# A change to a kernel

A Trainium2 kernel in raw Bass. Each change is traced through the code before it is run; then its result is given, and at the end why.

## The inputs

From the reference program:

~~~python
D_MODEL = 1024
BATCH = 1
SEQ = 512
DEPTH = 2
BLOCK = 128
RET_HEADS = 4
RET_DIM = 128
SB_HEADS = 8
SB_DIM = 64
DIFF_HEADS = 8
DIFF_DIM = 64
REL_BUCKETS = 32
REL_MAX_DIST = 128
D_FF = 2816
CONV_W = 3
ALPHA = (2 * DEPTH) ** 0.25
BETA = (8 * DEPTH) ** -0.25
LN_EPS = 1e-5
ROPE_BASE = 10000.0
RET_W = RET_HEADS * RET_DIM
SB_W = SB_HEADS * SB_DIM
EVEN_IN = 4 * RET_W + 3 * SB_W
EVEN_SPLITS = [RET_W, 2 * RET_W, 3 * RET_W, 4 * RET_W, 4 * RET_W + SB_W, 4 * RET_W + 2 * SB_W]
DIFF_W = DIFF_HEADS * 2 * DIFF_DIM
ODD_IN = 3 * DIFF_W
N_EVEN = (DEPTH + 1) // 2
N_ODD = DEPTH // 2
DEPTH_2 = 1
MEM_LEN = 256
EPS = 1e-6
SSD_INNER = 2 * D_MODEL
SSD_HEAD_DIM = 64
SSD_HEADS = SSD_INNER // SSD_HEAD_DIM
SSD_GROUPS = 4
SSD_HPG = SSD_HEADS // SSD_GROUPS
SSD_STATE = 128
SSD_CONV = 5
SSD_CHUNK = 128
SSD_XBC = SSD_INNER + 2 * SSD_GROUPS * SSD_STATE
ATTN_HEAD_DIM = 64
ATTN_Q_HEADS = D_MODEL // ATTN_HEAD_DIM
ATTN_KV_HEADS = 4
ATTN_WINDOW = 128
ATTN_BLOCK = 128
def setup_inputs(seed=0):
    out = dict(first_inputs(seed))
    for name, value in second_inputs(seed + 1).items():
        if name != "x":
            out[name + "_2"] = value
    return out
def setup_inputs(seed=0):
    import zlib
    import numpy as np
    out = dict(_drawn_inputs(seed))
    spreads = {}
    factors = {'lam_q1': 8.0,
     'lam_q2': 2.918,
     'lam_k2': 4.496,
     'subln_g': 8.0,
     'conv_b': 4.76,
     'norm_mix_g_2': 3.53,
     'conv_b_2': 3.3,
     'ssd_norm_g_2': 5.574,
     'attn_sink_2': 64.0,
     'norm_xattn_g_2': 8.0,
     'norm_mem_g_2': 8.0,
     'norm_ffn_g_2': 4.266,
     'norm_final_g_2': 8.058,
     'd_skip_2': 8.0}
    for name, (base, spread) in spreads.items():
        noise = np.random.default_rng([zlib.crc32(name.encode()), seed]).standard_normal(out[name].shape)
        drawn = base * np.exp(spread * noise) if base else spread * noise
        out[name] = __import__('jax').numpy.asarray(drawn.astype(out[name].dtype))
    for name, factor in factors.items():
        out[name] = (out[name] * factor).astype(out[name].dtype)
    return out
~~~

## The kernel

This version passes the check below. Parts that the changes do not touch are left out, as marked.

~~~python
import math
from contextlib import ExitStack
import numpy as np
import concourse.bass as bass
from concourse import mybir
F32 = mybir.dt.float32
F32R = mybir.dt.float32r
ALU = mybir.AluOpType
ACT = mybir.ActivationFunctionType
AX_X = mybir.AxisListType.X
ds = bass.ds
P = 128
S = 512
# ... lines 14 to 20 left out
SSD_TILES, GROUPS = 16, 4
# ... lines 22 to 63 left out
XH, XL = 0, 8
BIG = 16
RES = 60
# ... lines 67 to 74 left out
        first = n.start if isinstance(n, slice) else n
# ... lines 76 to 80 left out
    def at(self, first, offset, lo=0, hi=S):
# ... lines 82 to 101 left out
        self.bank, self.in_bank = bank, n
class PsBank:
    def __init__(self, ps, b):
        self.ps, self.b = ps, b
# ... lines 106 to 121 left out
def build(nc, dram, out):
    ctx = ExitStack()
    with ctx:
# ... lines 125 to 128 left out
        A = Slots(place("big", BIG, RES - BIG, F32), place("res_tmp", RES, N_SLOTS - RES, F32))
        AR = Slots(place("x_split", XH, BIG, F32R), place("big_r", BIG, RES - BIG, F32R))
# ... lines 131 to 137 left out
        ps = ctx.enter_context(nc.psum_tensor("ps", [P, 6, S], F32))
# ... lines 139 to 200 left out
        def ev(name):
            name = SHARED.get(name, (name, 0))[0]
            if name not in s:
                s[name] = sem(name)
            return s[name]
# ... lines 206 to 219 left out
        def load_unit(sp, u, wait=True):
# ... lines 221 to 232 left out
        def split_lo(dve, u):
# ... lines 234 to 236 left out
            dve.tensor_tensor(w_lo[:, u.slot], w_raw[:, u.slot], w_hi[:, u.slot].bitcast(F32),
                              ALU.subtract).then_inc(lo_done, 1)
        def product_tile(pe, u, t, hi, lo, blocks=(8,), n=S, ready=None):
# ... lines 240 to 242 left out
            for m in blocks:
                pe.wait_ge(lo_done, u.count + 1)
                for b in range(m):
# ... lines 246 to 249 left out
                    for w, x in ((wh, hi), (wh, lo), (wl, hi)):
                        for h in parts:
                            mm = pe.matmul(a[:, h], w, AR[:, x + k, h], start=(k == 0 and w is wh and x == hi and h.start == 0),
# ... lines 253 to 262 left out
        def half_tile(pe, u, t, hi, lo, blocks, h, start=True, free=True, done=False, tail=False,
# ... lines 264 to 268 left out
            for n, m in enumerate(blocks):
                pe.wait_ge(lo_done, u.count + 1)
                for b in range(m):
# ... lines 272 to 275 left out
                    for w, x in ((wh, hi), (wh, lo), (wl, hi)):
                        mm = pe.matmul(a[:, cols], w, AR[:, x + k, cols], start=(start and k == 0 and w is wh and x == hi),
# ... lines 278 to 355 left out
        def ln_hi_act(act, c, h, b, k):
            act.wait_ge(ev("ln_scaled"), KD * (LN_HALF[c] + h) + k + 1)
            act.activation(AR[:, XH + k, half(h)], A[:, RES + k, half(h)], ACT.Identity,
# ... lines 359 to 367 left out
        def ln_lo_dve(dve, c, h, b, k):
            dve.wait_ge(ev("x_hi"), KD * (LN_HALF[c] + h) + KD + k + 1)
            dve.scalar_tensor_tensor(AR[:, XL + k, half(h)], A[:, RES + k, half(h)], col(b, k),
                                     AR[:, XH + k, half(h)].bitcast(F32), ALU.add, ALU.subtract).then_inc(ev("x_lo"), 1)
# ... lines 372 to 464 left out
        def input_act(act):
            for k in range(KD):
                act.wait_ge(ev("x_t"), nth("x_t", k + 1))
                act.activation(AR[:, XH + k], ps[:, k % 6], ACT.Copy).then_inc(ev("x_hi"), 1)
        def input_dve(dve):
            for k in range(KD):
                dve.wait_ge(ev("x_hi"), k + 1)
                dve.tensor_tensor(AR[:, XL + k], ps[:, k % 6], AR[:, XH + k].bitcast(F32),
                                  ALU.subtract).then_inc(ev("x_lo"), 1)
# ... lines 474 to 573 left out
        def ret_act(act):
            table_of_exp_and_ln(act)
            act.wait_ge(ev("bias_out"), 16)
            for pair in PAIRS:
# ... lines 578 to 596 left out
                for h in pair:
                    act.wait_ge(ev("ret_y"), h + 1)
                    act.activation(AR[:, YH + h], o(h), ACT.Copy).then_inc(ev("y_hi"), 1)
        def ret_dve(dve):
# ... lines 601 to 608 left out
            for pair in PAIRS:
# ... lines 610 to 624 left out
                for h in pair:
                    dve.wait_ge(ev("y_hi"), h + 1)
                    dve.tensor_tensor(AR[:, YL + h], A[:, TMP + 6 + h % 2], AR[:, YH + h].bitcast(F32),
                                      ALU.subtract).then_inc(ev("y_lo"), 1)
# ... lines 629 to 677 left out
        def sb_act(act):
# ... lines 679 to 695 left out
            def result(t):
                act.wait_ge(ev("sb_o"), 2 * t + 2)
                act.activation(AR[:, YH + 4 + t], acc[t % 2][:], ACT.Copy).then_inc(ev("y_hi"), 1)
# ... lines 699 to 705 left out
        def sb_dve(dve):
# ... lines 707 to 722 left out
            def result(t):
                dve.wait_ge(ev("y_hi"), RET_H + t + 1)
                dve.tensor_tensor(AR[:, YL + 4 + t], acc[t % 2][:], AR[:, YH + 4 + t].bitcast(F32),
                                  ALU.subtract).then_inc(ev("y_lo"), 1)
# ... lines 727 to 745 left out
        def residual_x(dve, n):
            dve.tensor_tensor(A.at(RES, n), AR.at(XH, n).bitcast(F32), AR.at(XL, n).bitcast(F32),
# ... lines 748 to 765 left out
        def conv_up_act(act, stage):
            f = ffn_stage_numbers(stage)
            def body(i):
                for q in range(2):
# ... lines 770 to 782 left out
                    act.activation(AR.at(GH, 2 * i + q), prod, ACT.Copy).then_inc(ev("g_hi"), 1)
# ... lines 784 to 786 left out
        def conv_up_dve(dve, stage):
            f = ffn_stage_numbers(stage)
            def body(i):
                for q in range(2):
# ... lines 791 to 810 left out
                    dve.tensor_tensor(AR.at(GL, 2 * i + q), prod, AR.at(GH, 2 * i + q).bitcast(F32),
                                      ALU.subtract).then_inc(ev("g_lo"), 1)
# ... lines 813 to 898 left out
        def bias_dve(dve):
# ... lines 900 to 904 left out
            dve.tensor_tensor(small[:, 12:13], small[:, 11:12], small[:, 10:11], ALU.subtract).then_inc(ev("lam"), 1)
# ... lines 906 to 911 left out
        def copy_tiles_act(act, stage, first, n, base, scale=1.0):
# ... lines 913 to 999 left out
        def diff_act(act):
# ... lines 1001 to 1026 left out
            def y_hi(h):
                act.wait_ge(ev("d_y"), h + 1)
                act.activation(AR[:, DYH + h], A[:, DQ + h], ACT.Copy).then_inc(ev("y_hi"), 1)
# ... lines 1030 to 1041 left out
        def diff_dve(dve):
# ... lines 1043 to 1071 left out
            def y_lo(h):
                dve.wait_ge(ev("y_hi"), 8 + h + 1)
                dve.tensor_tensor(AR[:, DYL + h], A[:, DQ + h], AR[:, DYH + h].bitcast(F32),
                                  ALU.subtract).then_inc(ev("y_lo"), 1)
# ... lines 1076 to 1110 left out
        def rms_hi_act(act, c, k):
            act.wait_ge(ev("rms_h"), KD * c + k + 1)
            act.activation(AR[:, XH + k], A[:, TMP + k], ACT.Copy).then_inc(ev("h_hi"), 1)
# ... lines 1114 to 1122 left out
        def rms_lo_dve(dve, c, k):
            dve.wait_ge(ev("h_hi"), nth("h_hi", KD * c + k + 1))
            dve.tensor_tensor(AR[:, XL + k], A[:, TMP + k], AR[:, XH + k].bitcast(F32),
                              ALU.subtract).then_inc(ev("h_lo"), 1)
# ... lines 1127 to 1147 left out
        def mem_r(first, k):
            n, cols = mem_at(first, k)
            return AR[:, n, cols]
# ... lines 1151 to 1196 left out
        def mem_lo_dve(dve, k):
            dve.wait_ge(ev("mem_hi"), nth("mem_hi", k + 1))
            dve.tensor_tensor(mem_r(MEM_L, k), mem_a(MEM_N, k), mem_r(MEM_H, k).bitcast(F32),
                              ALU.subtract).then_inc(ev("mem_lo"), 1)
# ... lines 1201 to 1290 left out
        XT, XTOK, VH, VL = 56, 58, 16, 32
        ODD_EARLY, ODD_LATE = (VH + 12, 16), (BT, 4)
# ... lines 1293 to 1358 left out
            act.activation(d, d, ACT.Ln).then_inc(ev("s_logdt"), 1)
            def body(i):
                for j in range(4):
                    u = Units(UB["bcdt"] + 1 + j, i, 4)
                    t = Tiles(TB["bcdt"] + 1 + j, i, 4)
                    tile_done(act, u)
                    conv5_act(act, t, 4 * i + j, A.at(BT, 4 * i + j))
                    split_hi(act, u + RING)
            body(0)
            rows = rows_buf(0)
            act.wait_ge(ev("s_rows"), 8)
            for c in range(CH):
                act.activation(A[0:32, R_DIAG, c * P:(c + 1) * P], rows[0:32, FORE[c]:FORE[c] + P], ACT.Copy)
                at = BACK[c] + c * P
                ins = act.activation(A[32:64, R_DIAG, c * P:(c + 1) * P], rows[32:64, at:at + P], ACT.Copy)
            ins.then_inc(ev("s_rdiag"), 1)
            body(1)
            for n in range(2 * CH):
                evacuated(act, Tiles(TB["bcdt"] + 1 + n))
                act.activation(A[:, BT + n], A[:, BT + n], ACT.Silu).then_inc(ev("s_bc"), 1)
            table_of_exp_and_ln(act)
            act.wait_ge(ev("s_tab_t"), 1)
            tab_t = ps[:, 4].rearrange("p (k c h) -> p k c h", k=2, c=CH)
            for k in range(2):
                h, g = slice(32 * k, 32 * k + 32), slice(32 - 32 * k, 64 - 32 * k)
                act.activation(tab[:, 1, :, g], tab_t[:, 0, :, h], ACT.Copy).then_inc(ev("s_tab1"), 1)
        def bcdt_dve(dve):
            u, t = Units(UB["bcdt"]), Tiles(TB["bcdt"])
            r = slice(0, 64)
            a, d, e = acc[t.bank][r], A[r, DT], A[r, DA]
            dve.wait_ge(ev("x_saved"), 16)
            dve.memset(A[r, ONE_ROWS], 1.0).then_inc(ev("s_ones"), 1)
            dve.wait_ge(ev("s_log"), 1)
            dve.tensor_scalar(e, a, par[r, PAR["dtb"]:PAR["dtb"] + 1], 0.0, ALU.add,
                              ALU.max).then_inc(acc_free[t.bank], 1)
            evacuated(dve, t)
            dve.tensor_tensor(d, d, e, ALU.add).then_inc(ev("s_dt"), 1)
            dve.wait_ge(ev("s_dt"), 1)
            dve.wait_ge(ev("s_a"), 1)
            dve.tensor_scalar(e, d, small[r, 40:41], -1.0, ALU.mult, ALU.mult).then_inc(ev("s_dt"), 1)
            dve.wait_ge(ev("s_dt"), 2)
            dve.tensor_scalar(d, d, 2.0 ** -64, None, ALU.max).then_inc(ev("s_da"), 1)
            split_lo(dve, u + RING)
            rows = rows_buf(0)
            def running_sums(c):
                dve.tensor_tensor_scan(rows[0:32, FORE[c]:FORE[c] + LEN[c]], A[0:32, ONE_ROWS, 0:LEN[c]],
                                       A[0:32, DA, c * P:S], 0.0, ALU.mult, ALU.add).then_inc(ev("s_rows"), 1)
                n = LENB[c]
                dve.tensor_tensor_scan(rows[32:64, BACK[c]:BACK[c] + n][:, ::-1], A[32:64, ONE_ROWS, 0:n],
                                       A[32:64, DA, 0:n][:, ::-1], 0.0, ALU.mult, ALU.add).then_inc(ev("s_rows"), 1)
            dve.wait_ge(ev("s_ones"), 1)
            def body(i):
                for j in range(4):
                    u = Units(UB["bcdt"] + 1 + j, i, 4)
                    t = Tiles(TB["bcdt"] + 1 + j, i, 4)
                    conv5_dve(dve, t, 4 * i + j, 4 * i + j, A.at(BT, 4 * i + j))
                    split_lo(dve, u + RING)
                    if i == 0:
                        running_sums(j)
            body(0)
            body(1)
            dve.wait_ge(ev("s_tab1"), 2)
            tab_t = ps[:, 4].rearrange("p (k c h) -> p k c h", k=2, c=CH)
            for k in range(2):
                h, g = slice(32 * k, 32 * k + 32), slice(32 - 32 * k, 64 - 32 * k)
                dve.tensor_tensor(tab[:, 0, :, h], tab_t[:, 1, :, h], tab[:, 1, :, g],
                                  ALU.subtract).then_inc(ev("s_tab"), 1)
        def ssd_rows_dma(pool):
            rows = rows_buf(0)
            pool.wait_ge(ev("s_rows"), 8)
            for c in range(CH):
                for r, at, n in ((slice(0, 32), FORE[c], LEN[c]), (slice(32, 64), BACK[c], LENB[c])):
                    pool.dma_start(SCR_ROWS[:, at:at + n], rows[r, at:at + n]).then_inc(ev("s_rows_out"), 16)
            pool.wait_ge(ev("s_rows_out"), 2 * CH * 16)
            pool.wait_ge(ev("s_rdiag"), 1)
            for f in range(SSD_TILES):
                for c in range(CH):
                    before = f - 1 if c < 2 else f
                    for b in range(2):
                        if before >= 0:
# ... lines 1439 to 1444 stand in the diff
            return (3, 4, 5, 0 if g else 1)[c]
        def ssd_pe(pe):
            def heads(f, j, first=False):
                pe.wait_ge(ev("s_xtok"), f + 1)
                if not first or j >= 2:
                    pe.wait_ge(ev("s_v0"), f - 1)
                def x(b, c):
                    return A[:, XTOK + j % 2, c * P + 64 * b:c * P + 64 * b + 64]
                def o(b, lo, hi):
                    return ps[64 * b:64 * b + 64, j % 2, lo:hi]
                for c in range(CH):
                    pe.wait_ge(ev("s_w"), 8 * f + (2 * c + 3))
                    for b in range(2):
                        pe.matmul(o(b, c * P, S), x(b, c), fore(f, b, c), start=(c == 0), stop=False,
                                  skip_group_check=True)
                    for b in range(2):
# ... lines 1461 to 1466 stand in the diff
                mm.then_inc(ev("s_vsum"), 1)
            def c_times_b(g, first):
                pe.wait_ge(ev("s_bg"), g + 1)
                if first:
                    pe.wait_ge(ev("s_bc"), 2 * CH)
                    pe.wait_ge(ev("s_tab"), 2)
                for c in range(CH):
                    if c == 3 and not first:
                        pe.wait_ge(ev("s_v0"), 4 * g - 1)
                    pe.matmul(ps[:, cb_bank(g, c)], A[:, BG, c * P:(c + 1) * P], A.at(CT, g), start=True,
                              stop=True).then_inc(ev("s_cbt"), 1)
            def group(g, first=False):
                for j in range(4):
                    for m in range(2):
                        product_tile(pe, Units(UB["ssd"] + 2 * j + m, g, 8), Tiles(TB["ssd"] + 2 * j + m, g, 8), XH, XL)
                    if j == 0:
                        c_times_b(g, first)
                    if j == 1 and not first:
                        square_sum(g + (-1))
                    if j or not first:
                        heads(4 * g + (j - 1), (j - 1) % 4, first)
                    pe.wait_ge(ev("s_xt"), 4 * g + j + 1)
                    for c in range(CH):
                        mm = pe.transpose(ps[:, 2, c * P:(c + 1) * P], A[:, XT + j % 2, c * P:(c + 1) * P], ident)
                    mm.then_inc(ev("s_xtt"), 1)
            for g in range(GROUPS):
                group(g, g == 0)
            product_tile(pe, Units(UB["br_ssd"]), Tiles(TB["br_ssd"]), XH, XL)
            heads(SSD_TILES - 1, 3)
            square_sum(GROUPS - 1)
        def ssd_act(act):
            act.wait_ge(ev("s_bc"), 2 * CH)
            act.wait_ge(ev("kv_out"), nth("kv_out", 16))
            def squares(g):
                for k in range(4):
                    act.wait_ge(ev("s_v"), 4 * g + (k + 1))
                    act.activation(A.at(VH, 4 * g + k), A.at(VL, 4 * g + k), ACT.Square).then_inc(ev("s_vsq"), 1)
            def rstd(g):
                act.wait_ge(ev("s_vsum"), g + 1)
                act.activation(ps[:, 5], ps[:, 5], ACT.Ln, bias=col("eps", 1), scale=1.0 / S).then_inc(ev("s_vlog"), 1)
                act.wait_ge(ev("s_vlog"), g + 1)
                act.activation(ps[:, 5], ps[:, 5], ACT.Exp, scale=-0.5).then_inc(ev("s_vrstd"), 1)
            def highs(g):
                for k in range(4):
                    act.wait_ge(ev("s_bc"), 2 * CH)
                    act.wait_ge(ev("s_vn"), 4 * g + (k + 1))
                    act.activation(AR.at(VH, 4 * g + k), A.at(VL, 4 * g + k), ACT.Copy).then_inc(ev("s_vhi"), 1)
            def table_rest(g):
                for c in range(CH):
                    act.wait_ge(ev("s_cb"), 4 * g + c + 1)
                    t = ps[:, cb_bank(g, c)]
                    if c < 3:
                        ins = act.activation(cb_packed[:, FORE[c] + P:FORE[c] + LEN[c]], t[:, (c + 1) * P:S], ACT.Copy)
                    if c > 0:
                        ins = act.activation(cb_packed[:, BACK[c]:BACK[c] + c * P], t[:, 0:c * P], ACT.Copy)
                    ins.then_inc(ev("s_cb_rest"), 1)
            def group(g, first=False):
# ... lines 1524 to 1531 stand in the diff
                    x = A[:, XT + j % 2]
                    if not first or j >= 2:
                        act.wait_ge(ev("s_v0"), f - 1)
                    conv5_act(act, tx, 8 + f, x)
                    split_hi(act, ux + RING)
                    evacuated(act, tx)
                    act.activation(x, x, ACT.Silu).then_inc(ev("s_xt"), 1)
                    tile_done(act, ux + 1)
                    act.activation(A[:, VH + f], acc[(tx + 1).bank][:], ACT.Silu).then_inc(acc_free[(tx + 1).bank], 1)
                    if j == 0:
                        table_rest(g)
                    if j == 3 and not first:
                        highs(g - 1)
                    table_of_exp_and_ln(act)
                    if j == 1 and not first:
                        rstd(g - 1)
                    for c in range(CH):
                        if c == 2:
                            act.wait_ge(ev("s_xtt"), f + 1)
                            act.activation(A[:, XTOK + j % 2], ps[:, 2], ACT.Copy).then_inc(ev("s_xtok"), 1)
                            split_hi(act, ux + 1 + RING)
                        act.wait_ge(ev("s_cap"), 4 * f + (c + 1))
                        for b in range(2):
                            for k, w in ((0, fore(f, b, c)), (1, back(f, b, c))):
                                head = g * 8 + (2 * j + b + 32 * k)
                                ins = act.activation(w, w, ACT.Exp, bias=tab[:, 0, c, head:head + 1])
                            ins.then_inc(ev("s_e"), 1)
            act.activation(A[:, BG], A[:, BT], ACT.Copy).then_inc(ev("s_bg"), 1)
            for g in range(GROUPS):
                group(g, g == 0)
            squares(GROUPS - 1)
            rstd(GROUPS - 1)
            highs(GROUPS - 1)
        def ssd_dve(dve):
            dve.wait_ge(ev("s_tab"), 2)
            dve.memset(small[:, 41:42], 0.0).then_inc(ev("s_pv"), 2 * CH)
            dve.memset(small[:, 42:43], 0.0).then_inc(ev("s_w"), 1)
            def cap(f, head, c):
                dve.wait_ge(ev(row_in(f, c)), 32 * (f // 2 + 1 if c < 2 else f + 1))
                rows, at = both(f, c)
                x = rows[:, :, at + c * P:at + c * P + 2 * P].rearrange("p b (k n) -> p b k n", k=2)
                own = tab[:, 1, c].rearrange("p (k h) -> p h k", k=2)
                own = own[:, ds(head, 2)].rearrange("p h (k o) -> p h k o", o=1).to_broadcast([P, 2, 2, P])
                dve.tensor_tensor(x, x, own, ALU.min).then_inc(ev("s_cap"), 1)
            def times_cb(f, c):
                for b in range(2):
                    dve.wait_ge(ev("s_e"), 8 * f + (2 * c + b + 1))
                    w, cb = part(f, b, c), cb_packed[:, BACK[c]:BACK[c] + S + P]
                    dve.tensor_tensor(w, w, cb, ALU.mult).then_inc(ev("s_w"), 1)
            def out(f, j):
                v = A.at(VL, f)
                dve.wait_ge(ev("s_pv"), 8 * f + 4 * CH)
                dve.wait_ge(ev("s_xt"), f + 1)
                dve.scalar_tensor_tensor(v, A[:, XT + j % 2], col("dskip", f), ps[:, j % 2], ALU.mult,
                                         ALU.add).then_inc(ev("s_v0"), 1)
                dve.wait_ge(ev("s_v0"), f + 1)
                dve.tensor_tensor(v, v, A.at(VH, f), ALU.mult).then_inc(ev("s_v"), 1)
            def scaled(g):
                dve.wait_ge(ev("s_vrstd"), g + 1)
                for k in range(4):
                    v = A.at(VL, 4 * g + k)
                    dve.scalar_tensor_tensor(v, v, col("ssd_g", 4 * g + k), ps[:, 5], ALU.mult,
                                             ALU.mult).then_inc(ev("s_vn"), 1)
            def lows(g):
# ... lines 1596 to 1601 stand in the diff
                dve.wait_ge(ev("s_w"), 32 * g + 1)
                for c in range(CH):
                    dve.wait_ge(ev("s_cbt"), 4 * g + c + 1)
                    t = ps[:, cb_bank(g, c), c * P:(c + 1) * P]
                    at = BACK[c] + c * P
                    dve.tensor_tensor(cb_packed[:, FORE[c]:FORE[c] + P], t, upto, ALU.mult)
                    dve.tensor_tensor(cb_packed[:, at:at + P], t, onward, ALU.mult).then_inc(ev("s_cb"), 1)
            def group(g, first=False):
                for j in range(4):
                    f = 4 * g + j
                    ux, tx = Units(UB["ssd"] + 8 * g + 2 * j), Tiles(TB["ssd"] + 8 * g + 2 * j)
                    conv5_dve(dve, tx, f + 8, f + 8, A[:, XT + j % 2])
                    cap(f, g * 8 + 2 * j, 0)
                    cap(f, g * 8 + 2 * j, 1)
                    split_lo(dve, ux + RING)
                    if j == 0:
                        table_diagonals(g)
                        dve.wait_ge(ev("s_cb"), 4 * g + 4)
                        dve.wait_ge(ev("s_cb_rest"), 4 * g + 4)
                    times_cb(f, 0)
                    if j or not first:
                        out(f - 1, (j - 1) % 4)
                    times_cb(f, 1)
                    if j == 2 and not first:
                        scaled(g - 1)
# ... lines 1627 to 1633 stand in the diff
            for g in range(GROUPS):
                group(g, g == 0)
            out(SSD_TILES - 1, 3)
            scaled(GROUPS - 1)
            lows(GROUPS - 1)
        MIX = 48
        def br_ssd_pe(pe):
            gated_pe(pe, "br_ssd", VH, VL, (8, 8), ("s_vlo", 0))
        def gated_pe(pe, stage, hi, lo, blocks, ready):
            per = 1 + len(blocks)
            for j in range(KD):
                u, t = Units(UB[stage] + per * j), Tiles(TB[stage] + 2 * j)
                if j or stage != "br_ssd":
                    product_tile(pe, u, t, XH, XL)
                product_tile(pe, u + 1, t + 1, hi, lo, blocks, ready=None if j else ready)
        def gated_act(act, stage, first, blocks):
            if not first:
                act.wait_ge(ev("s_pv"), 2 * CH * (SSD_TILES + 1))
            per = 1 + len(blocks)
            def body(i):
                for j in range(4):
                    u, t = Units(UB[stage] + per * j, i, 4 * per), Tiles(TB[stage] + 2 * j, i, 8)
                    tile_done(act, u)
                    if 4 * i + j >= 2:
                        evacuated(act, t + (-3))
                        if first:
                            act.wait_ge(ev("mixed"), 4 * i + j - 1)
                    act.activation(A[:, TMP + j % 2], acc[t.bank][:], ACT.Sigmoid).then_inc(acc_free[t.bank], 1)
                    split_hi(act, u + RING)
                    for m in range(1, per):
                        split_hi(act, u + (m + RING))
            for i in range(2):
                body(i)
        def gated_dve(dve, stage, first, blocks):
            per = 1 + len(blocks)
            def body(i):
                for j in range(4):
                    u, t = Units(UB[stage] + per * j, i, 4 * per), Tiles(TB[stage] + 2 * j, i, 8)
                    n = 8 * first + 4 * i + j
                    m = A.at(MIX, 4 * i + j)
                    for k in range(per - 1):
                        split_lo(dve, u + (k + RING))
                    evacuated(dve, t)
                    tile_done(dve, u + 1, len(blocks))
                    g = A[:, TMP + j % 2]
                    if first:
                        dve.tensor_tensor(g, g, acc[(t + 1).bank][:], ALU.mult).then_inc(acc_free[(t + 1).bank], 1)
                        evacuated(dve, t + 1)
                        dve.tensor_tensor(m, m, g, ALU.add).then_inc(ev("mixed"), 1)
                    else:
                        dve.tensor_tensor(m, g, acc[(t + 1).bank][:], ALU.mult).then_inc(acc_free[(t + 1).bank], 1)
                    split_lo(dve, u + (per - 1 + RING))
            for i in range(2):
                body(i)
        WQ, WK, WV, WOH, WOL, W_SOFT = BIG, BIG + 8, BIG + 10, BIG + 12, BIG + 20, BIG + 28
        COS2, SIN2, BAND = 56, 57, 58
        N_Q = 8
        def qkv_pe(pe):
            linear_pe(pe, "qkv", XH, XL)
        def qkv_act(act):
            stage_evacuated(act, "br_ssd")
            def rotated(n):
                u, t = Units(UB["qkv"] + n), Tiles(TB["qkv"] + n)
                tile_done(act, u)
                if n >= 2:
                    act.wait_ge(ev("q_rot"), n - 1)
                x = A[:, TMP + n % 2]
                for r in range(0, P, 64):
                    act.activation(x[r:r + 32], acc[t.bank][r + 32:r + 64], ACT.Copy)
                    ins = act.activation(x[r + 32:r + 64], acc[t.bank][r:r + 32], ACT.Copy)
                ins.then_inc(ev("q_swap"), 1)
                split_hi(act, u + RING)
            for n in range(10):
                rotated(n)
            for n in (10, 11):
                u, t = Units(UB["qkv"] + n), Tiles(TB["qkv"] + n)
                tile_done(act, u)
                act.activation(A[:, WQ + n], acc[t.bank][:], ACT.Copy).then_inc(acc_free[t.bank], 1)
                split_hi(act, u + RING)
        def qkv_dve(dve):
# ... lines 1714 to 1795 left out
        def win_act(act):
# ... lines 1797 to 1818 left out
            def result(f):
                act.wait_ge(ev("w_o"), nth("w_o", f + 1))
                act.activation(AR[:, WOH + f], acc[f % 2][:], ACT.Copy).then_inc(ev("wo_hi"), 1)
# ... lines 1822 to 1829 left out
        def win_dve(dve):
# ... lines 1831 to 1859 left out
            def result(f):
                dve.wait_ge(ev("wo_hi"), nth("wo_hi", f + 1))
                dve.tensor_tensor(AR[:, WOL + f], acc[f % 2][:], AR[:, WOH + f].bitcast(F32),
                                  ALU.subtract).then_inc(ev("wo_lo"), 1)
# ... lines 1864 to 1876 left out
        def mix_act(act):
            for k in range(KD):
                act.wait_ge(ev("mixed"), k + 1)
                act.activation(AR[:, MH + k], A[:, MIX + k], ACT.Copy).then_inc(ev("m_hi"), 1)
            residual_act(act, "mix_out", 1)
        def mix_dve(dve):
            for k in range(KD):
                dve.wait_ge(ev("m_hi"), nth("m_hi", k + 1))
                dve.tensor_tensor(AR[:, ML + k], A[:, MIX + k], AR[:, MH + k].bitcast(F32),
                                  ALU.subtract).then_inc(ev("m_lo"), 1)
# ... lines 1887 to 1950 left out
        def xattn_act(act):
# ... lines 1952 to 1968 left out
            def result(h, k):
                n = XD * h + k
                act.wait_ge(ev("x_o"), nth("x_o", n + 1))
                act.activation(AR[:, XOH + n], acc[k][:], ACT.Copy).then_inc(ev("xo_hi"), 1)
# ... lines 1973 to 1982 left out
        def xattn_dve(dve):
# ... lines 1984 to 1996 left out
            def result(h, k):
                n = XD * h + k
                dve.wait_ge(ev("xo_hi"), nth("xo_hi", n + 1))
                dve.tensor_tensor(AR[:, XOL + n], acc[k][:], AR[:, XOH + n].bitcast(F32),
                                  ALU.subtract).then_inc(ev("xo_lo"), 1)
# ... lines 2002 to 2016 left out
        def ffn_act(act):
            def body(i):
                for q in range(2):
# ... lines 2020 to 2026 left out
                    act.activation(AR.at(GH, 2 * i + q), prod, ACT.Copy).then_inc(ev("g_hi"), 1)
            repeat(act, 11, body)
        def ffn_dve(dve):
            def body(i):
                for q in range(2):
# ... lines 2032 to 2042 left out
                    dve.tensor_tensor(AR.at(GL, 2 * i + q), prod, AR.at(GH, 2 * i + q).bitcast(F32),
                                      ALU.subtract).then_inc(ev("g_lo"), 1)
# ... lines 2045 to 2112 left out
        def _(pool):
# ... lines 2114 to 2135 left out
            pool.wait_ge(ev("s_vlo"), SSD_TILES)
# ... lines 2137 to 2301 left out
~~~

## The check

Each version is built for the chip and then run in the instruction-level simulator with its race detector on. The run must end, and the outputs must be finite and agree with the reference within bounds. A version can fail by a data race, a semaphore race, a deadlock, NaN or inf, wrong values, a read of memory that it has not written, or a refusal by the build. The simulator fills memory that was never written with NaN and refuses most reads of bytes that still belong to an earlier tile. The race detector takes semaphore waits and drains, with what follows from them, as order. Queue order serves between TensorE's matmuls and transposes, except in the row-tile case below; on another engine it does not order a compute instruction's write after an earlier compute instruction's read, whatever the distance. It also counts as data races, when nothing orders them, two engines on one PSUM bank and 32-partition quadrant, reads included; two matmuls from different row tiles of one tiling mode into one bank and quadrant; and two Pool instructions in which different Q7 cores both read or both write the same 16 partitions, the cores being counted from each operand's start partition. A wait on an engine's compute instruction covers its earlier compute instructions. Most reads of SBUF or PSUM bytes last written under another tensor's name are refused, padding included.

## Change 1, to the kernel above

~~~diff
--- before.py
+++ after.py
@@ -1439,6 +1439,16 @@
                             pool.wait_ge(ev("s_pv"), 8 * before + 2 * c + b + 1)
                         src = SCR_ROWS[2 * f + b:2 * f + b + 1, BACK[c]:BACK[c] + S + P].to_broadcast([P, S + P])
                         pool.dma_start(part(f, b, c), src).then_inc(ev(row_in(f, c)), 16)
+                if 1 <= f <= POOL_SQ:
+                    pool.wait_ge(ev("s_v"), f)
+                    pool.tensor_tensor(A[:, VH + f - 1], A[:, VL + f - 1], A[:, VL + f - 1],
+                                       ALU.mult).then_inc(ev("s_vsq"), 1)
+                if 8 <= f < 8 + POOL_LO:
+                    k = f - 8
+                    pool.wait_ge(ev("s_vhi"), k + 1)
+                    pool.tensor_tensor(AR[:, VL + k], A[:, VL + k], AR[:, VH + k].bitcast(F32),
+                                       ALU.subtract).then_inc(ev("s_vlo"), 1)
+        POOL_SQ, POOL_LO = 12, 8
         def row_in(f, c):
             return f"s_row_in{f % 2}{c}" if c < 2 else f"s_row_in{c}"
         def cb_bank(g, c):
@@ -1461,6 +1471,8 @@
                         pe.matmul(o(b, 0, LENB[c]), x(b, c), back(f, b, c),
                                   start=False, stop=(c == 3), skip_group_check=True).then_inc(ev("s_pv"), 1)
             def square_sum(g):
+                if g < GROUPS - 1:
+                    pe.wait_ge(ev("s_cb_rest"), 4 * g + 8)
                 for k in range(4):
                     pe.wait_ge(ev("s_vsq"), 4 * g + (k + 1))
                     mm = pe.matmul(ps[:, 5], ones, A.at(VH, 4 * g + k), start=(k == 0), stop=(k == 3))
@@ -1524,8 +1536,6 @@
                 for j in range(4):
                     f = 4 * g + j
                     ux, tx = Units(UB["ssd"] + 8 * g + 2 * j), Tiles(TB["ssd"] + 8 * g + 2 * j)
-                    if j == 1 and not first:
-                        squares(g - 1)
                     if j == 2 and g < GROUPS - 1:
                         act.activation(A[:, BG], A[:, BT + g + 1], ACT.Copy).then_inc(ev("s_bg"), 1)
                     tile_done(act, ux)
@@ -1596,6 +1606,8 @@
                 for k in range(4):
                     f = 4 * g + k
                     dve.wait_ge(ev("s_vhi"), f + 1)
+                    if f == POOL_LO:
+                        dve.wait_ge(ev("s_vlo"), POOL_LO)
                     dve.tensor_tensor(AR.at(VL, f), A.at(VL, f), AR.at(VH, f).bitcast(F32),
                                       ALU.subtract).then_inc(ev("s_vlo"), 1)
             def table_diagonals(g):
@@ -1627,7 +1639,7 @@
                     cap(f, g * 8 + 2 * j, 2)
                     cap(f, g * 8 + 2 * j, 3)
                     split_lo(dve, ux + 1 + RING)
-                    if j == 3 and not first:
+                    if j == 3 and g > 2:
                         lows(g - 1)
                     times_cb(f, 2)
                     times_cb(f, 3)
~~~

### Trace

1. Hunks in order.
 - Pool rows loop: squares of tiles 0..11 from VL (slots 32..) into VH (slots 16..), incrementing `s_vsq`. Then lows of tiles 0..7 into `AR[:, VL + k]`, incrementing `s_vlo`. The constants are 12 and 8.
 - `square_sum`: a new PE wait on `s_cb_rest` for g < 3, before bank 5 is written.
 - ACT `group`: `squares(g - 1)` and its `s_v` waits are removed.
 - DVE `lows`: at f == 8, a wait on `s_vlo` for 8.
 - DVE `group`: `lows(g - 1)` runs only for g > 2, so lows(0) and lows(1) leave with their `s_vhi` waits.

2. Coverage. Pool f = 1 squares tile 0, f = 12 squares tile 11, and `squares(GROUPS - 1)` on ACT does 12..15, giving 16. Pool f = 8..15 makes lows 0..7. DVE `lows(2)` in group 3 and the final `lows(3)` make 8..15, giving 16 again. This matches `pool.wait_ge(ev("s_vlo"), SSD_TILES)`.

3. Operands. Every new Pool operand is in SBUF slots 16..47, starts at partition 0, and is fp32 or F32R. No PSUM operand goes to Pool, so GpSimd's lack of PSUM access is not hit. All Pool compute starts at partition 0, so each 16-partition group keeps its core. The subtract has the same form as the DVE one, with an F32R output. The Trainium skill does not say whether Pool differs there. The square is written through `A` and read by PE through `A.at(VH, ...)`, the same name. The low reads `A[:, VL + k]`, last written by `scaled` through `A`, and `AR[:, VH + k]`, last written by `highs` through `AR`. The names agree.

4. Does the Pool square race on its tiles? For tile 3 at f = 4, Pool waits `s_v >= 4`. That comes from `dve.tensor_tensor(v, v, A.at(VH, f), ALU.mult)`, whose completion covers the VL write and the VH read. ACT's Silu into VH must also be earlier: ACT's Silu for tile 3 precedes its exps for f = 3. DVE waited on `s_e` for f = 3 in `times_cb` before `out(3)`, so the order carries over to Pool.

5. Could `scaled` overwrite VL while Pool still reads it? Chain: Pool `s_vsq` -> PE `square_sum` -> `s_vsum` -> ACT `rstd` -> `s_vrstd` -> DVE `scaled`. The wait on `s_vrstd` orders it. ACT `highs` overwrites VH only after `s_vn`, behind the PE reads of the squares.

6. Pool's own write after read on VL: the square of tile 0 reads slot 32 at f = 1, and the low writes slot 32 at f = 8. Queue order gives nothing here. The chain of step 5 continued through `s_vn` and `s_vhi` reaches `pool.wait_ge(ev("s_vhi"), k + 1)`, which orders the pair. That wait also puts ACT's read of VL before the in-place write.

7. Bank 5. `c_times_b(g)` writes banks 3, 4, 5 and 1 (or 0) at j == 0. `table_diagonals(g)` and `table_rest(g)` read them, and `square_sum(g - 1)` then writes bank 5 at j == 1. Formerly `s_vsq` from ACT came after `table_rest(g)`; is that order lost? With Pool incrementing, the new wait inside `square_sum(g')` is 4g' + 8. For g' = 0 it is 8, and `table_rest(0)` and `table_rest(1)` give 4 each, so 8 means group 1's table is fully read. For g' = 2 it is 16, all four tables. ACT waited `s_cb` for each c, so the DVE diagonal reads are also ordered. For g' = 3, `s_vsq` 13..16 comes from ACT after `table_rest(3)`. The threshold is exact.

8. What else did the old `s_vsq` wait give PE? Bank 0 (cb c = 3, g > 0) is next written by heads(4g), after `square_sum`'s `s_cb_rest` wait and after `s_w`, which itself follows `s_cb_rest` on DVE. Bank 2 transposes at j == 1 follow heads(4g), which waits `s_xtok >= 4g + 1`, the ACT read of bank 2. Bank 5 at the next `c_times_b(g)` against `scaled(g - 2)`: heads(4g - 2) waited on `s_w` from `times_cb(4g - 2, 3)`, issued after that `scaled`. Nothing is left open.

9. What did ACT lose with `s_v >= 4g` before j == 1? The write of XT + 1 at f = 4g + 1 follows `act.wait_ge(ev("s_v0"), f - 1)` = 4g, so out(4g - 1) has finished reading it. The BG copy at j == 2 follows `table_rest(g)`, whose `s_cb` rests on `s_cbt`, so PE has read the old BG. Both have their own waits.

10. DVE without lows(0) and lows(1): the following `times_cb(f, 2)` waits `s_e`, and the `times_cb(f, 0)` before it already waited for ACT past `highs(g - 1)`. No DVE read depended on the removed waits.

11. Semaphore races. `s_vsq`: could ACT's increment for tile 12 meet a wait meant for Pool? ACT's `squares(3)` runs after `rstd(2)`, which waits `s_vsum >= 3`, behind PE's wait for 12. The two sources are separated. `s_vlo`: DVE's first increment follows its wait for 8, when only Pool has incremented, and only 8 Pool increments exist. A PE wait on any value below 9 can be met by Pool alone. The `ready` body of `product_tile` is left out.

12. Deadlock, early trip f = 1. Pool issues rows c = 0, 1, then c = 2, 3 after heads(0) (`s_pv` 13..16), then waits `s_v >= 1`. DVE reaches out(0) after cap(1, 0), cap(1, 1) and `times_cb(1, 0)`, which need only rows already issued. Row 2 is not needed, so there is no cycle.

13. Middle trip f = 8. Pool's rows need heads(7), which PE runs at group 2 j == 0. out(7) then gives `s_v = 8`; it needs `table_diagonals(2)`, fed by `c_times_b(2)` before heads(7) on PE. Pool squares tile 7, so `s_vsq = 8`, and PE's `square_sum(1)` at j == 1 proceeds. Next Pool waits `s_vhi >= 1`, from `highs(0)` in ACT's f = 7, which needs `scaled(0)` at DVE f = 6. Both lie behind.

14. Last trips. At f = 12, `s_vhi >= 5` comes from `highs(1)` in ACT's f = 11. At f = 15 DVE passes cap(15, 2) and cap(15, 3), so all of Pool's row DMAs are issued. Pool then waits `s_vhi >= 8`, already met, and raises `s_vlo` to 8. DVE `lows(2)` waits `s_vhi` 9..12 from ACT's f = 15 `highs(2)`, which precedes the exps that DVE waited for. It then sees `s_vlo >= 8` and moves on.

15. Names. `POOL_SQ` and `POOL_LO` are bound in `build` after the function definition, as VH and VL are; the call is in a left-out part. `s_v`, `s_vhi` and `s_cb_rest` are waited elsewhere with plain counts, as here.

16. Weighing. No fault appears. The riskiest new access is PE's write of bank 5 in `square_sum` now that Pool produces the squares, closed by `pe.wait_ge(ev("s_cb_rest"), 4 * g + 8)`. What remains uncertain is the unseen call site and the builder's view of a Pool F32R output. The forecast is a pass.

Verdict before the run: it passes the check (chance of passing: 85 in 100).

### Result

The version passed the check. It also gave the right result on a Trainium2 chip.

## Why change 1 passed

A near version failed with a data race:

~~~text
PsumBankConflict: PSUM bank conflict (core 0): PE WRITE(ps) and the earlier Activation READ(ps) both use PSUM bank 7, partitions 0-31, and nothing orders them: the earlier instruction is Activation instruction #1001 and engine PE is only synchronized with Activation instructions through #996.
Prior Instruction I-16513 : ACT Activation out=[dt.float32@res_tmp_50_set+1280:[[8192, 128], [1, 256]]] in=[dt.float32@ps_set+2560:[[3072, 128], [1, 256]], 0, 1, 0] func=ActivationFunctionType.Copy  update:S[s_cb_rest]++1
[cut]
~~~

From that version to this one:

~~~diff
--- before.py
+++ after.py
@@ -1472,4 +1472,6 @@
                                   start=False, stop=(c == 3), skip_group_check=True).then_inc(ev("s_pv"), 1)
             def square_sum(g):
+                if g < GROUPS - 1:
+                    pe.wait_ge(ev("s_cb_rest"), 4 * g + 8)
                 for k in range(4):
                     pe.wait_ge(ev("s_vsq"), 4 * g + (k + 1))
~~~

The easiest place to break was `ps` bank 5. `cb_bank` puts c = 2 of each group there, ACT copies it out in `table_rest(g)`, and `square_sum(g - 1)` then overwrites it with `start=(k == 0)`. Before the change, ACT ran `squares(g - 1)` at j == 1, after `table_rest(g)` at j == 0. PE's wait on `s_vsq` therefore covered those reads. With Pool raising `s_vsq` for tiles 0 to 11, the waits for k = 0, 1 and 2 no longer say anything about the copies. Only the wait for k = 3 still follows them, through `out(4g - 1)` on DVE, which comes after `dve.wait_ge(ev("s_cb_rest"), 4 * g + 4)`. The matmul for k = 0 already overwrites the bank.

The new `pe.wait_ge(ev("s_cb_rest"), 4 * g + 8)` restores the order. Inside `square_sum` with g = 0, 1, 2 it asks for 8, 12, 16, which is all four increments of the table just built. For g = 3 ACT still makes the squares, after every table.

The near version lacks only this wait. Its message names an ACT read at `ps_set+2560`, which is 5 × 512, 256 columns wide, updating `s_cb_rest`: the copy `t[:, 0:c * P]` with c = 2. PE was synchronized with ACT only through #996, while the read is #1001. The PE write is likely the matmul into `ps[:, 5]`; its operands are cut.

The deciding rules come from the task's check: a wait on an engine's compute instruction covers its earlier compute instructions, and two engines on one bank and quadrant need order. The PSUM page of the Trainium skill also makes such a collision a hardware error.

The trace in hindsight. Step 7 decided it: it asked whether the order was lost when Pool took over `s_vsq` and found the new wait that supplies it, and its thresholds 8 and 16 recount correctly, as does the ACT source for tiles 12 to 15. Step 15 is false in "as VH and VL are": `XT, XTOK, VH, VL = 56, 58, 16, 32` is printed before `ssd_rows_dma`, while `POOL_SQ, POOL_LO` are bound after it. The counts in steps 12 to 14 hold. Step 11 left the `ready` body open and step 15 the unseen call site; step 3 left open the F32R output on Pool. The simulator pass settles these for the check, and the separate chip run shows the right result there.

To carry over. When a semaphore's producer moves to another engine, list the earlier instructions of the old engine that its waits also covered, above all reads of a PSUM bank the waiter overwrites, and find a wait that orders each.
